# A change to a kernel

A Trainium2 kernel in raw Bass. Each change is traced through the code before it is run; then its result is given, and at the end why.

## The inputs

From the reference program:

~~~python
D_MODEL = 1024
BATCH = 1
SEQ = 512
DEPTH = 1
DEC_BATCH = 8
DEC_SEQ = 1
PAST_LEN = 4096
PAGE_SIZE = 128
W_SCONV = D_MODEL
K_SCONV = 3
W_CCONV = D_MODEL
K_CCONV = 31
D_IN_ALL = 3 * W_SCONV + 2 * W_CCONV + 2 * D_MODEL
N_EXPERTS = 64
TOP_K = 8
N_GROUPS = 8
TOPK_GROUPS = 4
D_EXPERT = D_MODEL // 4
D_SHARED = D_EXPERT
ROUTED_SCALE = 2.5
RMS_EPS = 1e-6
LN_EPS = 1e-5
kernel_name = "hybrid_gconv_conformer_moe_step"
_drawn_inputs = setup_inputs
def setup_inputs(seed: int = 0) -> dict:
    key = jax.random.key(seed)
    ks = list(jax.random.split(key, 40))
    nrm = lambda k, shape, s: jax.random.normal(k, shape, jnp.float32) * s
    L, D, E, F = DEPTH, D_MODEL, N_EXPERTS, D_EXPERT
    return {
        'x_prompt': nrm(ks[0], (BATCH, SEQ, D), 1.0),
        'x_sample': nrm(ks[1], (DEC_BATCH, DEC_SEQ, D), 1.0),
        'state_sconv': nrm(ks[2], (L, DEC_BATCH, K_SCONV - 1, W_SCONV), 1.0),
        'state_cconv': nrm(ks[3], (L, DEC_BATCH, K_CCONV - 1, W_CCONV), 0.5),
        'c_prompt': nrm(ks[4], (BATCH, D), 1.0),
        'c_sample': nrm(ks[5], (DEC_BATCH, D), 1.0),
        'w_ada': nrm(ks[6], (L, D, 6 * D), 0.5 * D ** -0.5),
        'b_ada': nrm(ks[7], (L, 6 * D), 0.02),
        'g_pre1': 1.0 + nrm(ks[8], (L, D), 0.02),
        'g_post1': 1.0 + nrm(ks[9], (L, D), 0.02),
        'g_pre2': 1.0 + nrm(ks[10], (L, D), 0.02),
        'g_post2': 1.0 + nrm(ks[11], (L, D), 0.02),
        'w_in': nrm(ks[12], (L, D, D_IN_ALL), D ** -0.5),
        'w_sconv': nrm(ks[13], (L, K_SCONV, W_SCONV), K_SCONV ** -0.5),
        'w_out_a': nrm(ks[14], (L, W_SCONV, D), W_SCONV ** -0.5),
        'w_cconv': nrm(ks[15], (L, K_CCONV, W_CCONV), K_CCONV ** -0.5),
        'b_cconv': nrm(ks[16], (L, W_CCONV), 0.02),
        'ln_g': 1.0 + nrm(ks[17], (L, W_CCONV), 0.02),
        'ln_b': nrm(ks[18], (L, W_CCONV), 0.02),
        'w_out_b': nrm(ks[19], (L, W_CCONV, D), W_CCONV ** -0.5),
        'b_out_b': nrm(ks[20], (L, D), 0.02),
        'w_o': nrm(ks[21], (L, D, D), D ** -0.5),
        'w_router': nrm(ks[22], (L, D, E), D ** -0.5),
        'e_bias': nrm(ks[23], (L, E), 0.01),
        'w1': nrm(ks[24], (L, E, D, F), D ** -0.5),
        'w3': nrm(ks[25], (L, E, D, F), D ** -0.5),
        'w2': nrm(ks[26], (L, E, F, D), F ** -0.5),
        'ws1': nrm(ks[27], (L, D, D_SHARED), D ** -0.5),
        'ws3': nrm(ks[28], (L, D, D_SHARED), D ** -0.5),
        'ws2': nrm(ks[29], (L, D_SHARED, D), D_SHARED ** -0.5),
    }
def setup_inputs(seed=0):
    import zlib
    import numpy as np
    out = dict(_drawn_inputs(seed))
    spreads = {}
    factors = {'g_post1': 3.122, 'g_post2': 8.0, 'ln_g': 5.758}
    for name, (base, spread) in spreads.items():
        noise = np.random.default_rng([zlib.crc32(name.encode()), seed]).standard_normal(out[name].shape)
        drawn = base * np.exp(spread * noise) if base else spread * noise
        out[name] = __import__('jax').numpy.asarray(drawn.astype(out[name].dtype))
    for name, factor in factors.items():
        out[name] = (out[name] * factor).astype(out[name].dtype)
    return out
~~~

## The kernel

This version passes the check below. Parts that the changes do not touch are left out, as marked.

~~~python
from contextlib import ExitStack
import concourse.bass as bass
from concourse import mybir
F32 = mybir.dt.float32
F32R = mybir.dt.float32r
F16 = mybir.dt.float16
I32 = mybir.dt.int32
U32 = mybir.dt.uint32
ALU = mybir.AluOpType
ACT = mybir.ActivationFunctionType
AX = mybir.AxisListType
ds = bass.ds
# ... lines 13 to 17 left out
def build_program(
    nc, x_prompt, x_sample, state_sconv, state_cconv, c_prompt, c_sample,
    w_ada, b_ada, g_pre1, g_post1, g_pre2, g_post2, w_in, w_sconv, w_out_a,
    w_cconv, b_cconv, ln_g, ln_b, w_out_b, b_out_b, w_o, w_router, e_bias,
    w1, w3, w2, ws1, ws3, ws2,
    y_prompt, y_sample, new_sconv_p, new_sconv_s, new_cconv_p, new_cconv_s,
):
# ... lines 25 to 27 left out
    T = NP + NS
    HT = T // 2
    C = D // P
    KS, KC = w_sconv.shape[1], w_cconv.shape[1]
    E, FE = w1.shape[1], w1.shape[3]
# ... lines 33 to 42 left out
    assert T % 2 == 0 and FT == 2 and C == 8 and LAST == NS and E == 64 and NP % P == 0
    h2_rows = nc.dram_tensor("h2_rows", (T, D), F32, kind="Internal").ap()
    y_rows = nc.dram_tensor("y_rows", (T * TOPK, D), F32, kind="Internal").ap()
    g2_rows = nc.dram_tensor("g2_rows", (NSEQ, D), F32, kind="Internal").ap()
    x1_dram = nc.dram_tensor("x1_dram", (T, D), F32, kind="Internal").ap()
    ctx = ExitStack()
    with ctx:
        def sb(name, shape, dt=F32):
            return ctx.enter_context(nc.sbuf_tensor(name, shape, dt))
        def sem(name):
            return ctx.enter_context(nc.semaphore(name))
        SLOT = 6144
        RING = 4
        R = C * T
        UNIT = C * P
        RAW0, SPLIT0, ROWS0 = 3 * R, 3 * R + 5 * UNIT, 3 * R + 9 * UNIT
        def parts(*sizes):
            with ExitStack() as inner:
                return [inner.enter_context(nc.sbuf_tensor(f"{n}", [P, size], dt)) for n, size, dt in sizes]
        DEEP = RING + 2
        w6 = parts(("w6", RING * SLOT + 2 * R + 2 * SLOT, F32))[0]
        slot_at = [s_ * SLOT + (2 * R if s_ >= RING else 0) for s_ in range(DEEP)]
# ... lines 65 to 72 stand in the diff
        def tiles(t):
            return t[:, :].rearrange("p (c t) -> p c t", c=C)
        h_hi, h_lo, va_hi = (tiles(t) for t in s_areas[0:3])
# ... lines 76 to 82 stand in the diff
               for a in [RAW0 + n * UNIT for n in range(5)] + [RAW5, RAW5 + UNIT]]
        NU = 7
        tT = rflat[:, 2 * R:3 * R].rearrange("p (c t) -> p c t", c=C)
        late_w = rflat[:, 2 * R:2 * R + 4 * UNIT].rearrange("p (k n) -> p k n", k=C)
        ada_k = [rflat[:, a:a + 2 * UNIT] for a in [2 * k * UNIT for k in range(6)] + [SPLIT0 + 2 * UNIT, RAW5]]
        arow = rflat[:, ROWS0:ROWS0 + 512]
        assert RAW5 + 2 * UNIT <= RING * SLOT
        def region(n):
            return act5[:, n * R:(n + 1) * R].rearrange("p (c t) -> p c t", c=C)
        xT, hT, cv, va, mT = (region(n) for n in range(5))
        gb = hT
        x_tok = cv.rearrange("p c t -> p (c t)")[:, 0:4 * D].rearrange("p (i d) -> p i d", i=4)
        va_flat = act5[:, 3 * R:4 * R]
        x_stok = va_flat[0:NS, 0:D]
        c_tok = va_flat[0:NSEQ, D:2 * D]
        vrow = va_flat[:, 2 * D:2 * D + P]
        wcrow = va_flat[0:124, 2 * D + P:2 * D + 3 * P].rearrange("p (a c) -> p a c", a=2)
        sarow = va_flat[:, 2 * D + 3 * P:2 * D + 4 * P]
        p2row = va_flat[0:C, 2 * D + 4 * P:2 * D + 5 * P]
        assert 2 * D + 5 * P <= R
        sbrow = act5[0:120, 4 * R:4 * R + 2 * D].rearrange("p (a d) -> p a d", a=2)
        o = 2 * R + SLOT
        x1tok = act5[:, o:o + TT * D].rearrange("p (i d) -> p i d", i=TT)
        hx = ring[:, 0, 4 * D:6 * D].rearrange("p (b d) -> p b d", b=2)
        hflat = act5[:, R:2 * R]
        yb = hflat[:, 2 * D:4 * D].rearrange("p (b d) -> p b d", b=2)
        xflat = act5[:, 0:R]
# ... lines 110 to 118 left out
        assert o <= 2 * D
# ... lines 120 to 125 left out
        assert o <= R
        def slot_part(s_, a, n):
            if s_ < RING:
                return ring[:, s_, a:a + n]
            a += (s_ - RING) * SLOT + 2 * R
# ... lines 131 to 153 left out
        eactT = parts(("eactT", 256, F32))[0][:, :].rearrange("p (f s) -> p f s", f=2)
# ... lines 155 to 158 left out
        stB = act5[:, 4 * R + 2 * D:4 * R + 2 * D + C * NS * (KC - 1)].rearrange("p (c n) -> p c n", c=C)
        assert 2 * D + C * NS * (KC - 1) <= R
# ... lines 161 to 170 left out
        scr = sb("scr", [P, 4, T])
        ain, acs, abs_, vv = (scr[:, n, :] for n in range(4))
        rs = sb("rs", [P, T])
        tail = sb("tail", [P, C, 48])
        sflat = scr[:, :, :].rearrange("p n t -> p (n t)")
        one_of = act5[:, 2 * R + SLOT:2 * R + 2 * SLOT]
# ... lines 177 to 180 left out
        assert TT * (NA + NB) <= SLOT
# ... lines 182 to 197 left out
        scT = parts(("scT", C * P // CG, F32))[0][:, :].rearrange("p (c s) -> p c s", c=C)
# ... lines 199 to 223 left out
        out_done = sem("out_done")
# ... lines 225 to 229 left out
        w_raw = [sem(f"w_raw_{s}") for s in range(NU)]
        items_used = sem("items_used")
        dve_step = sem("dve_step")
        pool_step = sem("pool_step")
        names = ("w_hi w_lo ada_row arow_done ada_T h_dve va_hi_act va_lo_pool h_lo_dve cv_lo_dve m_lo_dve sg_done ain_done acs_done abs_done glu_done ada2_done u_done v_done va_done "
# ... lines 235 to 238 left out
                 "lt_act score0_dve score_s_act mask_dve rank_pe idx_dve table_dve late_chain t_dve "
                 "g_done m_done m_chain t_cp stat_mm sqd idx_ab idx_mm hx_T hx_done "
                 "m_hi_dve aff_act gp_pe gm_dve early_dve early_pe last_pass_dve x1t_T x1t_done x1t_dve h2_dve oneE_dve sh_mm sh_ev sh_act "
                 "idx_pe xe_dve ex1 ex3 ex_sil ex_mul exA ea_act "
                 "ex_y ex_yd gcopy scopy passed yb_free es_dve es_pe "
                 "yacc fin_sq root_act fin_out").split()
        S = {n: sem(n) for n in names}
        rows_out = [sem(f"rows_out{b}") for b in range(2)]
        xg_in = [sem(f"xg_in{b}") for b in range(2)]
        y_out = [sem(f"y_out{b}") for b in range(2)]
        y_first_in = sem("y_first_in")
        y_last_in = [sem(f"y_last_in{b}") for b in range(TT - 1)]
        order = tuple(range(TT))
        tile_out = [sem(f"tile_out{b}") for b in range(3)]
        g2_out, g2_in = sem("g2_out"), sem("g2_in")
        bank_of = (6, 0, 2, 4, 6)
        smp_in = sem("smp_in")
        LA = 7
        def flat(ap):
            return ap.rearrange("p c t -> p (c t)")
        half = [(0, HT), (HT, T)]
        HALF = 2 * P
        part = {"A": (0, HALF), "B": (HALF, T)}
# ... lines 262 to 275 stand in the diff
        stat_no = {x: 2 + n for n, x in enumerate(stat_order)}
        square_no = {x: C + 1 + n for n, x in enumerate(square_order)}
        STATS = 1 + len(stat_order)
        root_no = {"A1": 1, "A2": 2, "B1": 3, "B2": 4}
        rs_no = {"A1": 3, "A2": 4, "B1": 5, "B2": 6}
        turn_no = {"A1": 1, "A2": C + 2, "B1": C + 3, "B2": 2 * C + 4}
        block = ctx.enter_context(nc.Block())
        @block.sync
        def _(sp):
            def w_src(t, col, n):
                return t[0, :, col:col + n].rearrange("(k p) n -> p k n", p=P)
            sp.dma_start(x_tok, x_prompt[0].rearrange("(i p) d -> p i d", p=P)).then_inc(x_in, 16)
            def passed():
                sp.sem_inc(S["passed"], 1)
            def input_weights(it, first=False):
                def ada_chunk(s):
                    chunk = it * 1024 + (s * 512 + 2 * D)
                    if not first:
                        chunk = sp.snap(chunk, min_val=2 * D, max_val=6 * D - 512)
                    sp.wait_ge(S["ada_row"], it * 2 + (s + 1))
# ... lines 296 to 298 left out
                for jj in range(2):
                    j = it * 2 + jj
                    for i, a in enumerate((4, 3, 0, 2, 1, 5, 6)):
                        if i == 5:
                            sp.wait_ge(S["ada_T"], 1)
                        sp.wait_ge(S["w_lo"], it * 14 + (NU * jj + i + 1))
                        passed()
                        sp.dma_start(raw[i], w_in[0, :, ds(j * P + a * D, P)].rearrange("(k p) n -> p k n", p=P)
                                     ).then_inc(w_raw[i], 16)
                        if first and jj == 0 and i == 0:
                            for k in range(C):
                                sp.dma_start(ada_k[k], w_ada[0, k * P:(k + 1) * P, 0:4 * 512]).then_inc(ada_in[k], 16)
                                if k == 3:
                                    st_rows = state_cconv.rearrange("l n k d -> (l n k) d").rearrange("(a r) d -> r a d", a=2)
                                    for r in (slice(0, 112), slice(112, 120)):
                                        sp.dma_start(sbrow[r], st_rows[r]).then_inc(st_in, 16)
                            sp.dma_start(ebias[:, :], e_bias.to_broadcast([P, E])).then_inc(late_in, 16)
                        if jj == 0 and i == 3:
                            ada_chunk(0)
                        if jj == 1 and i == 3:
                            ada_chunk(1)
            input_weights(0, True)
            with sp.Fori(1, C // 2) as it:
                input_weights(it)
            def up_weights(e, slot, both=((w1, 0), (w3, 1))):
                for w_, m in both:
                    sp.dma_start(w13[slot][:, m],
                                 w_[0, ds(e, 1), :, :].rearrange("a (p k) n -> p (a k n)", p=P)).then_inc(w_big[slot], 16)
# ... lines 327 to 349 stand in the diff
            up_weights(1, 2, ((w1, 0),))
            sp.wait_ge(rows_out[0], 16 * 3)
            sp.wait_ge(rows_out[1], 16 * 2)
            down_weights(5, 0)
            sp.wait_ge(S["idx_mm"], 1)
            up_weights(4, 5)
            down_weights(4, 5)
            sp.wait_ge(S["sh_mm"], 2 * FT)
            up_weights(5, 0)
            sp.wait_ge(S["table_dve"], 1)
            def refill(e, before, u):
                slot = (u + 1) % DEEP
                steps = sp.value_load(used_by[0:1, ds(before, 1)], min_val=1, max_val=STEPS)
                sp.wait_ge(S["ex3"], steps)
                passed()
                up_weights(e, slot)
                sp.wait_ge(S["ex_y"], steps + 1)
                passed()
                down_weights(e, slot)
            with sp.Fori(1, 4) as g:
# ... lines 370 to 432 left out
            sp.wait_ge(out_done, 16 * 6)
# ... lines 434 to 436 left out
        def _(pool):
# ... lines 438 to 445 left out
            pool.sem_inc(S["w_lo"], NU)
# ... lines 447 to 488 left out
            def split_lo(n, raw_slot, b):
                pool.wait_ge(S["w_hi"], n + 1)
                pool.tensor_tensor(wsplit[:, b, 1], raw[raw_slot], wsplit[:, b, 0], ALU.subtract).then_inc(S["w_lo"], 1)
# ... lines 492 to 502 left out
            with pool.Fori(0, C // 2) as it:
                for jj in range(2):
                    j = it * 2 + jj
                    for i in range(NU):
                        f = NU * jj + i
                        split_lo(it * 14 + (f + 2), (i + 2) % NU, f % 2)
                        if i == 3:
                            pool.wait_ge(S["acs_done"], j + 2)
                            pool.wait_ge(S["ain_done"], j + 2)
                            pool.wait_ge(S["v_done"], j + 1)
                            pool.tensor_tensor(up[:, KS - 1:], acs[:, 0:NP], ain[:, 0:NP], ALU.mult).then_inc(S["pool_chain"], 1)
                            pool.tensor_tensor(us[:, :, KS - 1], acs[:, NP:T], ain[:, NP:T], ALU.mult).then_inc(S["pool_chain"], 1)
                            pool.tensor_copy(us[:, :, 0:KS - 1],
                                             vecs[:, V_SA:V_SA + 128].rearrange("p (n k c) -> p n k c", n=NS, c=C)[:, :, :, ds(j, 1)]
                                             .rearrange("p n k c -> p n (k c)")).then_inc(S["pool_chain"], 1)
                            pool.wait_ge(S["pool_chain"], j * 4 + 3)
                            pool.tensor_copy(tail[:, ds(j, 1), 38:40].rearrange("p a n -> p (a n)"), up[:, NP:NP + 2]).then_inc(S["pool_chain"], 1)
                            pool.wait_ge(S["pool_chain"], j * 4 + 4)
                            pool.tensor_copy(tail[:, ds(j, 1), 40:48].rearrange("p a n -> p (a n)"), us[:, :, KS - 1]).then_inc(S["u_done"], 1)
                        if i == 5:
                            gated(j)
                        if jj == 1 and i in (2, 3, 4, 6):
                            with pool.If(it > C // 2 - 2):
                                for c in {2: (0, 1), 3: (2, 3), 4: (4, 5), 6: (6, 7)}[i]:
# ... lines 527 to 534 stand in the diff
                pool.wait_ge(S["sh_ev"], 2 * f + 2)
                pool.tensor_tensor(scr[:, 2 + f, :], sg[:, :], rs[:, :], ALU.mult).then_inc(S["sh_act"], 1)
            shared_gated(0)
            pool.wait_ge(rows_out[0], 16 * 3)
            pool.wait_ge(rows_out[1], 16 * 2)
            pool.wait_ge(S["idx_dve"], 2)
            pool.wait_ge(g2_out, 16)
            last_row, last_y = pool.alloc_register("last_row"), pool.alloc_register("last_y")
            pool.reg_mov(last_row, 4 * T - 1)
            pool.reg_mov(last_y, T * TOPK - 1)
            def wait_here():
                pool.sem_inc(S["passed"], 1)
            def gather(p, u):
                pool.tensor_copy(gidx[:, 4 * u:4 * u + 4], idxG[:, ds(p * 4, 4)]).then_inc(S["gcopy"], 1)
                pool.wait_ge(S["gcopy"], p + 1)
                wait_here()
                for g in range(4):
                    at = 4 * u + g
                    pool.indirect_dma_start(out=xgs[u][:, g * QR:(g + 1) * QR], out_offset=None,
                                            in_=h2_rows.rearrange("t (q d) -> (t q) d", q=4),
# ... lines 555 to 610 left out
        def _(act):
            def mark(ins, name):
                ins.then_inc(S[name], 1)
            def split_hi(raw_slot, b, loads):
                act.wait_ge(w_raw[raw_slot], loads)
                act.activation(wsplit[:, b, 0], raw[raw_slot], ACT.Copy).then_inc(S["w_hi"], 1)
# ... lines 617 to 637 left out
            mark(act.activation(xT[:, :, NP:T], ps[:, 5, 0:C * NS].rearrange("p (c s) -> p c s", c=C), ACT.Copy), "xs_act")
            act.wait_ge(S["cT_pe"], 1)
            act.wait_ge(consts, 12)
            mark(act.activation(scT[:, :, 0:NSEQ], ps[:, 4, 0:C * NSEQ].rearrange("p (c s) -> p c s", c=C), ACT.Copy), "cT_act")
            for c in range(C):
                act.wait_ge(S["xT_pe"], c + 1)
                mark(act.activation(xT[:, c, 0:NP], ps[:, c % 4, 0:NP], ACT.Copy), "xT_act")
# ... lines 645 to 649 left out
            mark(act.activation(rs[:, 0:3 * Q].rearrange("p (q n) -> p q n", q=3), ps[:, 1:4, 0:Q], ACT.Copy), "xrt_act")
            mark(act.activation(rs[:, 3 * Q:4 * Q], ps[:, 7, 0:Q], ACT.Copy), "xrt_act")
            W2 = NS * (KC - 1)
            for b in range(4):
                act.wait_ge(S["stB_pe"], b + 1)
                mark(act.activation(stB[:, 2 * b:2 * b + 2, :].rearrange("p c n -> p (c n)"), ps[:, 4 + b, 0:2 * W2],
                                    ACT.Copy), "stB_act")
            act.wait_ge(S["vecs_pe"], 1)
            mark(act.activation(vecs[:, 0:NV], ps[:, 1, 0:NV], ACT.Copy), "vecs_act")
            act.wait_ge(S["ada_row"], 1)
            mark(act.activation(arow, ps[:, 0, :], ACT.Copy), "arow_done")
            split_hi(1, 1, 16)
            for c in range(C):
# ... lines 663 to 668 left out
                mark(act.activation(h_hi[:, c, 0:NP], hT[:, c, 0:NP], ACT.Copy), "h_act")
            act.dma_start(new_cconv_s[0, :, 0:KC - 2, :], state_cconv[0, :, 1:KC - 1, :]).then_inc(out_done, 16)
            act.dma_start(new_sconv_s[0, :, 0:KS - 2, :], state_sconv[0, :, 1:KS - 1, :]).then_inc(out_done, 16)
            def va_split(c):
                act.wait_ge(S["va_done"], c + 2)
                act.activation(va_hi[:, c, :], va[:, c, :], ACT.Copy).then_inc(S["va_hi_act"], 1)
# ... lines 675 to 678 left out
            def ada_rows(row, before):
                act.wait_ge(S["ada_row"], row)
                act.wait_ge(S["ada_T"], before)
                act.activation(arow[:, 0:512], ps[:, 4, :], ACT.Copy).then_inc(S["arow_done"], 1)
            with act.Fori(0, C // 2) as it:
                for jj in range(2):
                    j = it * 2 + jj
                    for i in range(NU):
                        f = NU * jj + i
                        bank = 2 * (f % 2)
                        act.wait_ge(items_used, it * 14 + (f + 1))
                        split_hi((i + 2) % NU, f % 2, it * 32 + 16 * (jj + (i + 2) // NU + 1))
# ... lines 691 to 693 left out
                        elif i == 2:
                            act.wait_ge(S["u_done"], j + 1)
                            taken(lambda a, b: ain[:, a:b], ACT.Copy, bank, "ain_done")
                            act.wait_ge(S["glu_done"], j + 2)
                            act.activation(tail[:, ds(j, 1), 0:KC - 1].rearrange("p a n -> p (a n)"), glu[:, NP:NP + KC - 1], ACT.Copy)
                            act.activation(tail[:, ds(j, 1), KC - 1:KC - 1 + NS].rearrange("p a n -> p (a n)"),
                                           glus[:, :, KC - 1], ACT.Copy)
                        elif i == 3:
                            taken(lambda a, b: acs[:, a:b], ACT.Copy, bank, "acs_done")
                        elif i == 4:
                            act.wait_ge(S["va_done"], j + 1)
                            taken(lambda a, b: abs_[:, a:b], ACT.Copy, bank, "abs_done")
                        elif i == 5:
                            taken(lambda a, b: mT[:, ds(j, 1), a:b].rearrange("p c t -> p (c t)"), ACT.Sigmoid, bank, "g_done")
                        elif i == 6:
# ... lines 709 to 719 left out
            def next_unit(n):
                k = n - 56 + 2
                act.wait_ge(items_used, n + 1)
                split_hi(k % 4, n % 2, 16 * (8 + k // 4 + 1))
            def square(c):
                if c >= 4:
                    act.wait_ge(S["cen_dve"], 2 + max(1, c - 4))
                act.activation(scr[:, c % 4, :], cv[:, c, :], ACT.Square).then_inc(S["sqd"], 1)
# ... lines 728 to 749 left out
            next_unit(60)
            for j in range(2, 5):
                silu(j)
            next_unit(61)
            for j in range(5, C):
                silu(j)
            act.wait_ge(S["tails_pe"], 1)
            mark(act.activation(tailrows[:, :], ps[0:48, 6:8, :].rearrange("p b n -> p (b n)"), ACT.Copy), "tailrows_act")
            act.wait_ge(S["tails_pe"], 2)
            mark(act.activation(grow, ps[0:NSEQ, 4:6, :].rearrange("p b n -> p (b n)"), ACT.Copy), "tailrows_act")
            act.dma_start(wr, w_router[0].rearrange("(k p) e -> p k e", p=P)).then_inc(late_in, 16)
            act.wait_ge(S["tailrows_act"], 2)
            act.dma_start(g2_rows, grow).then_inc(g2_out, 16)
            act.dma_start(new_cconv_p[0, 0], tailrows[0:KC - 1, :]).then_inc(out_done, 16)
            act.dma_start(new_cconv_s[0, :, KC - 2, :], tailrows[KC - 1:KC - 1 + NS, :]).then_inc(out_done, 16)
            act.dma_start(new_sconv_p[0, 0], tailrows[38:40, :]).then_inc(out_done, 16)
            act.dma_start(new_sconv_s[0, :, KS - 2, :], tailrows[40:48, :]).then_inc(out_done, 16)
            for n in range(62, 72):
                next_unit(n)
            def split_ahead(n):
# ... lines 770 to 776 stand in the diff
                s, c = x.split()
                c, (a, b) = int(c), part[s[0]]
                if s[1] == "2":
                    act.wait_ge(S["x1_dve"], c + 1 + (C if s[0] == "B" else 0))
                if c >= 4:
                    act.wait_ge(S["stat_mm"], stat_no[f"{s} {c - 4}"])
                act.activation(scr[:, c % 4, a:b], (tT if s[1] == "1" else xT)[:, c, a:b], ACT.Square).then_inc(S["sqd"], 1)
            def root(s):
                n = quarter[s[0]]
                act.wait_ge(S["stat_mm"], stat_no[f"{s} {C - 1}"])
                mark(act.activation(sg[:, 0:n], ps[:, stat_bank[s], 0:n], ACT.Sqrt, bias=eps[:, 0:1]), "root_act")
            def root_rows(s):
                n, (a, b) = quarter[s[0]], part[s[0]]
                act.wait_ge(S["stat_mm"], stat_no[f"all {s}"])
                mark(act.activation(rs[:, a:b].rearrange("p (q t) -> p q t", q=4), ps[:, 4:8, 0:n], ACT.Copy), "lrt_act")
            for u in range(2 * C):
# ... lines 793 to 799 stand in the diff
                for x in squares_after[u]:
                    square_of(x)
                if u == 8:
# ... lines 803 to 811 stand in the diff
                act.activation(x1tok[:, i, :], ps[:, 1:3, :].rearrange("p b n -> p (b n)"), ACT.Copy).then_inc(S["x1t_done"], 1)
            def x1_out(i):
                act.wait_ge(S["x1t_done"], i + 1)
                act.dma_start(x1_dram[i * P:(i + 1) * P, :], x1tok[:, i, :]).then_inc(spill, 16)
            lt = scr[:, 0, :]
            def logits_rows(h):
                a, b = part[h]
                act.wait_ge(S["logits_pe"], "AB".index(h) + 1)
                mark(act.activation(lt[:, a:b], ps[:, 0, 0:wide[h]], ACT.Copy), "lt_act")
            root("B1")
            x1_rows(0)
            root_rows("B1")
            x1_out(0)
            for c in range(4):
                square_of(f"B2 {c}")
            x1_rows(1)
            for c in range(4, C):
                square_of(f"B2 {c}")
            root("B2")
            x1_out(1)
            logits_rows("A")
# ... lines 833 to 849 left out
            def h2_rows_out(i):
# ... lines 851 to 854 left out
                elif i == 4:
                    act.wait_ge(rows_out[0], 16 * 2)
                act.activation(t[0:n, :], ps[0:n, 4:6, :].rearrange("p b n -> p (b n)"), ACT.Copy).then_inc(S["hx_done"], 1)
# ... lines 858 to 865 left out
            def shared_value(f):
                act.wait_ge(S["sh_mm"], 2 * f + 2)
                act.activation(rs[:, 0:HALF], ps[:, 3 - 3 * f, HALF:2 * HALF], ACT.Copy)
                act.activation(rs[:, HALF:T], ps[:, 2, 0:T - HALF], ACT.Copy).then_inc(S["sh_ev"], 1)
# ... lines 870 to 878 left out
            def evict(p, u):
                act.wait_ge(S["ex_y"], p + 1)
                act.wait_ge(S["yb_free"], p + 1)
                act.activation(yb[:, 1 - u, :], ps[:, 4:6, :].rearrange("p b n -> p (b n)"), ACT.Copy).then_inc(S["ex_yd"], 1)
# ... lines 883 to 886 left out
            def one_pass(p, u):
                evict(p, u)
                for f in range(FT):
# ... lines 890 to 892 left out
                    act.activation(eactT[:, f, :], ps[:, 2 + f, 2 * P:3 * P], ACT.Copy).then_inc(S["ea_act"], 1)
# ... lines 894 to 904 left out
            for n in range(TT):
                rows, f = (P if order[n] < TT - 1 else LAST), bank_of[n]
                act.wait_ge(S["stat_mm"], STATS + n + 1)
                act.activation(sflat[0:rows, 0:D], ps[0:rows, f:f + 2, :].rearrange("p b n -> p (b n)"), ACT.Square,
# ... lines 909 to 912 left out
        def _(dve):
# ... lines 914 to 921 left out
            def bc(ap, n):
                return ap.unsqueeze(len(ap.shape)).to_broadcast(list(ap.shape) + [n])
# ... lines 924 to 930 left out
            tt(hT[:, :, NP:T], xT[:, :, NP:T], xT[:, :, NP:T], ALU.mult).then_inc(S["xsq_dve"], 1)
            for c in range(C):
                dve.wait_ge(S["xT_act"], c + 1)
                tt(hT[:, c, 0:NP], xT[:, c, 0:NP], xT[:, c, 0:NP], ALU.mult).then_inc(S["xsq_dve"], 1)
# ... lines 935 to 937 left out
            for c in range(C):
                link(tt(hT[:, c, :], xT[:, c, :], rs[:, :], ALU.mult), "xn_dve", wait=False)
# ... lines 940 to 962 left out
            with dve.Fori(0, C // 2) as it:
                for jj in range(2):
# ... lines 965 to 973 left out
                    dve.wait_ge(items_used, it * 14 + (NU * jj + 2))
# ... lines 975 to 987 left out
                    for k in range(2, KC):
# ... lines 989 to 992 left out
                        elif k == 6:
                            chain(dve.tensor_reduce(smp[:, 0, :], tmps[:, :, :], AX.X, ALU.add))
                        elif k == 8:
                            chain(ts(at(cv[:, ds(j, 1), NP:T]), smp[:, 0, :], vecs[:, ds(j + V_BC, 1)], None, ALU.add))
                        elif k == 16:
# ... lines 998 to 1000 left out
                        elif k in (18, 20):
# ... lines 1002 to 1004 left out
                        elif k == 22:
                            chain(tt(tmps[:, :, 0:KS], us[:, :, :], ws.to_broadcast([P, NS, KS]), ALU.mult))
                        elif k == 24:
                            dve.tensor_reduce(vv[:, NP:T], tmps[:, :, 0:KS], AX.X, ALU.add).then_inc(S["v_done"], 1)
                        elif k == 26 and jj == 1:
# ... lines 1010 to 1017 left out
                    assert n[0] == KA, n[0]
# ... lines 1019 to 1021 left out
            def merge_a(j):
                dve.wait_ge(items_used, 57 + j)
# ... lines 1024 to 1035 left out
            for c in range(1, C):
                dve.wait_ge(S["sqd"], c + 1)
                link(tt(sg[:, :], scr[:, 0, :] if c == 1 else sg[:, :], scr[:, c % 4, :], ALU.add), "cen_dve")
# ... lines 1039 to 1053 left out
            with dve.Fori(0, 2) as it:
                for jj in range(4):
                    j = it * 4 + jj
                    dve.wait_ge(items_used, it * 4 + (65 + jj))
# ... lines 1058 to 1066 left out
                    tt(m_lo[:, ds(j, 1), :].rearrange("p a t -> p (a t)"), mj, hj, ALU.subtract).then_inc(S["m_lo_dve"], 1)
# ... lines 1068 to 1077 left out
            def residual(h):
                a, b = part[h]
                e = min(b, NP)
                for c in range(C + 1):
                    if c < C:
                        stt(out=tT[:, c, a:e], in0=tT[:, c, a:e], scalar=ada[:, 2, c, 0:1], in1=rs[:, a:e],
                            op0=ALU.mult, op1=ALU.mult).then_inc(S["t_dve"], 1)
                    if c > 0:
                        dve.wait_ge(S["t_dve"], turn_no[h + "1"] + c)
                        tt(xT[:, c - 1, a:b], xT[:, c - 1, a:b], tT[:, c - 1, a:b], ALU.add).then_inc(S["x1_dve"], 1)
            turned_root("A1")
            residual("A")
            turned_root("A2")
            for c in range(C):
                link(tt(hT[:, c, 0:HALF], xT[:, c, 0:HALF], rs[:, 0:HALF], ALU.mult), "x1n_dve", wait=False)
# ... lines 1093 to 1095 left out
            turned_root("B1")
            link(tt(smp[:, :, :], tT[:, :, NP:T], ada[:, 2, :, 1:NSEQ], ALU.mult))
            link(tt(tT[:, :, NP:T], smp[:, :, :], rs[:, NP:T].unsqueeze(1).to_broadcast([P, C, NS]), ALU.mult))
            residual("B")
            turned_root("B2")
            link(tt(smp[:, :, :], xT[:, :, NP:T], rs[:, NP:T].unsqueeze(1).to_broadcast([P, C, NS]), ALU.mult))
            link(tt(smp[:, :, :], smp[:, :, :], s1[:, :, 1:NSEQ], ALU.mult))
            link(tt(hT[:, :, NP:T], smp[:, :, :], ada[:, 3, :, 1:NSEQ], ALU.add), "h2_s_dve")
            for c in range(C):
                link(tt(hT[:, c, HALF:NP], xT[:, c, HALF:NP], rs[:, HALF:NP], ALU.mult), "x1n_dve", wait=False)
# ... lines 1106 to 1211 left out
            link(ts(one64[0:1, :], beyond, RING - 1.5, 2.0 * R, ALU.is_gt, ALU.mult))
            link(ts(beyond, beyond, 1.0, float(SLOT), ALU.add, ALU.mult))
# ... lines 1214 to 1298 left out
        def _(pe):
# ... lines 1300 to 1318 left out
            def quarter_stat(bank, src, c):
                for q in range(CG):
                    ins = mm(ps[32 * q:32 * q + 32, bank, 0:Q], avg[:, 0:32], src[:, q * Q:(q + 1) * Q], start=(c == 0), stop=(c == C - 1))
# ... lines 1322 to 1370 left out
            def product(bank, w, src):
                for h, (a, b) in enumerate(half):
                    for k in range(C):
                        ins = mm(ps[:, bank + h, 0:HT], w[:, k, :], src[:, k, a:b], start=(k == 0), stop=(k == C - 1))
                return ins
            def split_product(n, b, bank, hi, lo):
                pe.wait_ge(S["w_lo"], n + NU + 1)
                for h, (p, q) in enumerate(half):
                    for k in range(C):
                        mm(ps[:, bank + h, 0:HT], wsplit[:, b, 0, k, :], hi[:, k, p:q], start=(k == 0), stop=False)
                        mm(ps[:, bank + h, 0:HT], wsplit[:, b, 0, k, :], lo[:, k, p:q], start=False, stop=False)
                        ins = mm(ps[:, bank + h, 0:HT], wsplit[:, b, 1, k, :], hi[:, k, p:q], start=False, stop=(k == C - 1))
                ins.then_inc(items_used, 1)
            def first_product(n, b, bank, hi, lo, hi_done, lo_done, apart=0):
                pe.wait_ge(S["w_lo"], n + NU + 1)
                def high(k):
                    pe.wait_ge(S[hi_done], k + 1)
                    for a in range(2):
                        for h, (p, q) in enumerate(half):
                            mm(ps[:, bank + h, 0:HT], wsplit[:, b, a, k, :], hi[:, k, p:q], start=(k == 0 and a == 0), stop=False)
                def low(k):
                    pe.wait_ge(S[lo_done], k + 1)
                    for h, (p, q) in enumerate(half):
                        ins = mm(ps[:, bank + h, 0:HT], wsplit[:, b, 0, k, :], lo[:, k, p:q], start=False, stop=(k == C - 1))
# ... lines 1395 to 1401 left out
                ins.then_inc(items_used, 1)
# ... lines 1403 to 1413 left out
            with pe.Fori(0, C // 2) as it:
                for jj in range(2):
                    j = it * 2 + jj
                    for i in range(NU):
                        f = NU * jj + i
                        if i < 2:
                            pe.wait_ge(S["g_done"], it * 4 + (2 * jj + i + 1))
                        elif i == 2:
# ... lines 1422 to 1427 left out
                        elif jj == 0 and i == 3:
                            pe.wait_ge(S["ada2_done"], it + 1)
                            ada_turn(0, it * 2 + 2)
                        elif jj == 0 and i == 6:
                            ada_chunk(it * 32 + 32, it * 2 + 2)
                        elif jj == 1 and i == 1:
# ... lines 1434 to 1442 left out
            for j in range(C):
# ... lines 1444 to 1451 left out
                elif j == 3:
                    pe.wait_ge(S["cen_dve"], 2 + C - 1)
                    mark(mean_of(6, sg), "stat_mm")
                elif j == 5:
# ... lines 1456 to 1468 left out
                    split_product(it * 4 + (64 + jj), jj % 2, 2 * (jj % 2), s_hi, cv_lo)
            pe.wait_ge(S["m_done"], 16)
            pe.wait_ge(S["tailrows_act"], 2)
            def to_all(s):
                n = quarter[s[0]]
                pe.wait_ge(S["t_dve"], turn_no[s])
                for q in range(CG):
                    ins = mm(ps[:, 4 + q, 0:n], pick[32 * q:32 * q + 32, :], sg[32 * q:32 * q + 32, 0:n],
                             start=True, stop=True)
                mark(ins, "stat_mm")
            def statistic(x):
                s, c = x.split()
                if s == "all":
                    to_all(c)
                    return
                n, at, c = quarter[s[0]], part[s[0]][0], int(c)
                pe.wait_ge(S["sqd"], square_no[x])
                for q in range(CG):
                    ins = mm(ps[32 * q:32 * q + 32, stat_bank[s], 0:n], avg[:, 0:32], scr[:, c % 4, at + q * n:at + (q + 1) * n],
                             start=(c == 0), stop=(c == C - 1))
# ... lines 1489 to 1497 stand in the diff
                    pe.wait_ge(S["t_cp"], u - 1)
                for k in range(C):
                    if u == 0:
                        pe.wait_ge(S["m_hi_dve"], k + 1)
                    mm(out, hi[:, k, :], m_hi[:, k, a:b], start=(k == 0), stop=False)
                    mm(out, lo[:, k, :], m_hi[:, k, a:b], start=False, stop=False)
                    if u == 0:
                        pe.wait_ge(S["m_lo_dve"], k + 1)
                    ins = mm(out, hi[:, k, :], m_lo[:, k, a:b], start=False, stop=(k == C - 1))
                ins.then_inc(items_used, 1)
            for u in range(2 * C):
                half_product(u)
                for x in stats_after[u]:
                    statistic(x)
            def x1_T(i):
                n = P if i < TT - 1 else LAST
                b = (1, 1, 6, 4, 1)[i]
                for c in range(C):
                    ins = tr(ps[0:n, b + c // 4, (c % 4) * P:(c % 4 + 1) * P], xT[:, c, i * P:i * P + n], ident[:, :])
                ins.then_inc(S["x1t_T"], 1)
            def logits(h):
                a, b = part[h]
                for k in range(C):
                    if h == "A":
                        pe.wait_ge(S["h2_dve"], k + 1)
                    elif k < C - 2:
# ... lines 1524 to 1529 left out
            def shared_up(f, m, h, k0=0, k1=C):
                w = ws13[:, m].rearrange("p (k n) -> p k n", k=C)[:, :, f * P:(f + 1) * P]
                a, b = part[h]
                at = HALF * m if h == "A" else 0
                bank = 3 - 3 * f if h == "A" else 1 + m
                for k in range(k0, k1):
                    ins = mm(ps[:, bank, at:at + b - a], w[:, k, :], hT[:, k, a:b], start=(k == 0), stop=(k == C - 1))
                if h == "B" and k1 == C:
                    ins.then_inc(S["sh_mm"], 1)
            pe.wait_ge(S["t_cp"], 16)
            x1_T(0)
            statistic("B1 7")
            statistic("all B1")
            pe.wait_ge(late_in, 32)
            pe.wait_ge(S["t_cp"], 17)
            logits("A")
            pe.wait_ge(S["x1t_done"], 1)
            x1_T(1)
            pe.wait_ge(w_late, 16 * C + 32)
            shared_up(0, 0, "A", 0, 4)
            for c in range(4):
                statistic(f"B2 {c}")
            shared_up(0, 0, "A", 4, C)
            for c in range(4, C):
                statistic(f"B2 {c}")
            statistic("all B2")
            pe.wait_ge(S["x1t_done"], 2)
            x1_T(4)
            pe.wait_ge(S["lrt_act"], 6)
            x1_T(2)
            x1_T(3)
# ... lines 1561 to 1567 stand in the diff
            for i in range(TT):
                n = P if i < TT - 1 else LAST
                ins = mm(ps[0:n, 6, i * E:(i + 1) * E], scr[:, 0, i * P:i * P + n], fold2, start=True, stop=True)
            mark(ins, "logits_pe")
            def h2_T(i):
                n = P if i < TT - 1 else LAST
                if i > 0:
                    pe.wait_ge(S["hx_done"], i)
                for c in range(C):
                    ins = tr(ps[0:n, 4 + c // 4, (c % 4) * P:(c % 4 + 1) * P], hT[:, c, i * P:i * P + n], ident[:, :])
# ... lines 1578 to 1584 stand in the diff
            shared_up(0, 0, "B", 4, C)
            pe.wait_ge(S["mask_dve"], 1)
            for i in range(TT):
                for q in range(i):
                    mm(ps[:, 6, i * E:(i + 1) * E], ones16[:, :], mask16[:, q, :], start=(q == 0), stop=False)
                mm(ps[:, 6, i * E:(i + 1) * E], upper[:, :], mask16[:, i, :], start=(i == 0), stop=True)
            for i in range(TT):
                ins = mm(ps[:, 6, RE:RE + E], ones16[:, :], mask16[:, i, :], start=(i == 0), stop=(i == TT - 1))
            mark(ins, "rank_pe")
            h2_T(3)
            shared_up(0, 1, "B")
            h2_T(4)
            shared_up(1, 0, "A")
            for i in range(TT):
                pe.wait_ge(S["idx_ab"], i + 1)
                for k in range(TOPK):
                    ins = mm(ps[:, 7, 0:2 * JOBS], oneA[:, i, k // 2, :, k % 2],
                             oneB[:, i, k // 2, :, :, k % 2].rearrange("p a n -> p (a n)"), start=(i == 0 and k == 0),
                             stop=(i == TT - 1 and k == TOPK - 1))
            ins.then_inc(S["idx_mm"], 1)
# ... lines 1605 to 1614 left out
            shared_up(1, 1, "A")
            pe.wait_ge(S["sh_ev"], 1)
            shared_up(1, 0, "B")
            pe.wait_ge(S["sh_ev"], 2)
            shared_up(1, 1, "B")
# ... lines 1620 to 1682 left out
            def shared_down(n):
                i, f = order[n], bank_of[n]
                rows = P if i < TT - 1 else LAST
                for h in range(2):
                    for k in range(FT):
                        mm(ps[0:rows, f + h, :], scr[:, 2 + k, i * P:i * P + rows], ws2_in[k][:, h * 512:(h + 1) * 512],
# ... lines 1689 to 1710 left out
            def gated_rows(n, h, src):
                i, f = order[n], bank_of[n]
                for c in range(2):
                    for b in range(4):
                        part, n = src[i][0] if b < src[i][0][1] else src[i][1]
# ... lines 1716 to 1742 left out
_INS = ['x_prompt', 'x_sample', 'state_sconv', 'state_cconv', 'c_prompt', 'c_sample', 'w_ada', 'b_ada',
        'g_pre1', 'g_post1', 'g_pre2', 'g_post2', 'w_in', 'w_sconv', 'w_out_a', 'w_cconv', 'b_cconv', 'ln_g', 'ln_b',
        'w_out_b', 'b_out_b', 'w_o', 'w_router', 'e_bias', 'w1', 'w3', 'w2', 'ws1', 'ws3', 'ws2']
def kernel(**inputs):
# ... lines 1747 to 1762 left out
    return tuple(r.results[0][f"out_{i}_dram"] for i in range(len(shapes)))
~~~

## The check

Each version is built for the chip and then run in the instruction-level simulator with its race detector on. The run must end, and the outputs must be finite and agree with the reference within bounds. A version can fail by a data race, a semaphore race, a deadlock, NaN or inf, wrong values, a read of memory that it has not written, or a refusal by the build. The simulator fills memory that was never written with NaN and refuses most reads of bytes that still belong to an earlier tile.

## Change 1, to the kernel above

~~~diff
--- before.py
+++ after.py
@@ -65,8 +65,7 @@
         s_areas = parts(("h_s_hi", R, F32R), ("h_lo_m_hi", R, F32R), ("va_hi", R, F32R), ("rawpad", 5 * UNIT, F32),
                         ("wsplit", 4 * UNIT, F32R))
         ring = sb("ring", [P, RING, SLOT])
-        w3_hi, w3_lo = (t[:, :].rearrange("p (k n) -> p k n", k=C) for t in parts(
-            ("before_w3", 2 * R + SLOT, F32), ("w3_hi", UNIT, F32R), ("w3_lo", UNIT, F32R))[1:3])
+        kept = parts(("before_kept", 2 * R, F32), ("kept", 12 * UNIT, F32R))[1][:, :].rearrange("p (b a k n) -> p b a k n", b=6, a=2, k=C)
         x_areas = parts(("xpad", 2 * R, F32), ("cv_lo", R, F32R), ("va_lo", R, F32R), ("m_lo", R, F32R))
         xe = parts(("before_xe", R + D, F32), ("xe", D, F32))[1][:, :].rearrange("p (c s) -> p c s", c=C)
         act5 = sb("act5", [P, 5 * R])
@@ -76,7 +75,8 @@
         s_hi, m_hi = h_hi, h_lo
         cv_lo, va_lo, m_lo = (tiles(t) for t in x_areas[1:4])
         wsplit = s_areas[4][:, :].rearrange("p (b a k n) -> p b a k n", b=2, a=2, k=C)
-        w_turn = [(wsplit[:, b, 0], wsplit[:, b, 1]) for b in range(2)] + [(w3_hi, w3_lo)]
+        w_kept = [(t[:, b, 0], t[:, b, 1]) for t, n in ((wsplit, 2), (kept, 6)) for b in range(n)]
+        assert 12 * UNIT <= 2 * SLOT
         rflat = ring[:, :, :].rearrange("p s n -> p (s n)")
         RAW5 = ROWS0 + 512
         raw = [rflat[:, a:a + UNIT].rearrange("p (k n) -> p k n", k=C)
@@ -262,14 +262,13 @@
         wide = {"A": HALF, "B": T - HALF}
         quarter = {"A": HALF // 4, "B": (T - HALF) // 4}
         stat_bank = {"A1": 6, "A2": 4, "B1": 3, "B2": 4}
-        stats_after = {0: [], 8: ["A1 7"], 9: ["B1 0", "all A1"], 10: ["B1 1"], 11: ["B1 2", "A2 0", "A2 1"],
-                       12: ["B1 3", "A2 2", "A2 3", "A2 4"], 13: ["B1 4", "A2 5", "A2 6", "A2 7"], 14: ["B1 5", "all A2"], 15: ["B1 6"]}
+        stats_after = {0: [], 8: ["A1 7"], 9: ["B1 0", "all A1"], 10: ["B1 1"], 11: ["B1 2", "A2 0", "A2 1", "A2 2", "A2 3"],
+                       12: ["B1 3", "A2 4", "A2 5", "A2 6", "A2 7"], 13: ["B1 4", "all A2"], 14: ["B1 5"], 15: ["B1 6"]}
         for u in range(1, C):
             stats_after[u] = [f"A1 {u - 1}"]
         squares_after = {u: [f"A1 {u}"] if u < C else [f"B1 {u - C}"] for u in range(2 * C)}
-        squares_after[10] += ["A2 0", "A2 1"]
-        squares_after[11] += ["A2 2", "A2 3", "A2 4"]
-        squares_after[12] += ["A2 5", "A2 6", "A2 7"]
+        squares_after[10] += [f"A2 {c}" for c in range(4)]
+        squares_after[11] += [f"A2 {c}" for c in range(4, C)]
         last_stats = ["B1 7", "all B1"] + [f"B2 {c}" for c in range(C)] + ["all B2"]
         stat_order = [x for u in range(2 * C) for x in stats_after[u]] + last_stats
         square_order = [x for u in range(2 * C) for x in squares_after[u]] + [f"B2 {c}" for c in range(C)]
@@ -327,23 +326,23 @@
             def down_weights(e, slot):
                 sp.dma_start(w2raw[slot],
                              w2[0, ds(e, 1), :, :].rearrange("a (p k) n -> p (a k) n", p=P)).then_inc(w2_in[slot], 16)
-            for k in range(4 * C):
-                w = (w_out_a, w_out_b, w_o, w_o)[k // C]
+            for k in range(3 * C):
+                w = (w_out_a, w_out_b, w_o)[k // C]
                 sp.wait_ge(S["w_lo"], 56 + k + (1 if k < 4 else 4))
                 sp.dma_start(raw[k % 4], w_src(w, k % C * P, P)).then_inc(w_raw[k % 4], 16)
                 if k in (20, 21):
                     sp.wait_ge(items_used, 72)
                     sp.dma_start(ws13[:, k - 20].rearrange("p (k n) -> p k n", k=C), w_src((ws1, ws3)[k - 20], 0, FE)).then_inc(w_late, 16)
-                elif k in (23, 25):
-                    up_weights(3, 4, (((w1, 0), (w3, 1))[(k - 23) // 2],))
-                elif k == 27:
-                    down_weights(3, 4)
-            sp.wait_ge(items_used, 88)
+            sp.wait_ge(S["w_lo"], 80 + NU)
+            up_weights(1, 2, ((w3, 1),))
+            sp.wait_ge(items_used, 72 + C + 2)
             sp.wait_ge(out_done, 16 * 6)
             up_weights(2, 3)
             down_weights(2, 3)
-            up_weights(1, 2, ((w3, 1),))
             down_weights(1, 2)
+            sp.wait_ge(items_used, 72 + C + 5)
+            up_weights(3, 4)
+            down_weights(3, 4)
             sp.wait_ge(S["x1_dve"], 2 * C)
             up_weights(0, 1)
             down_weights(0, 1)
@@ -527,8 +526,10 @@
                                     va_rest(c)
             for n in range(58, 72):
                 split_lo(n, (n - 56) % 4, n % 2)
-            for n in range(72, 88):
-                hi, lo = w_turn[(n - 72) % 3]
+            for n in range(72, 80):
+                hi, lo = w_kept[n - 72]
+                if n == 73:
+                    pool.wait_ge(S["m_lo_dve"], C)
                 pool.wait_ge(S["w_hi"], n + 1)
                 pool.tensor_tensor(lo, raw[(n - 56) % 4], hi, ALU.subtract).then_inc(S["w_lo"], 1)
             def shared_gated(f):
@@ -770,7 +771,7 @@
                 act.wait_ge(items_used, max(72, n - 2))
                 k = n - 56
                 act.wait_ge(w_raw[k % 4], 16 * (8 + k // 4 + 1))
-                act.activation(w_turn[(n - 72) % 3][0], raw[k % 4], ACT.Copy).then_inc(S["w_hi"], 1)
+                act.activation(w_kept[n - 72][0], raw[k % 4], ACT.Copy).then_inc(S["w_hi"], 1)
             split_ahead(74)
             preload(ACT.Sqrt)
             def square_of(x):
@@ -793,7 +794,7 @@
                 j, h = u % C, "AB"[u // C]
                 a, b = part[h]
                 act.wait_ge(items_used, 73 + u)
-                if u < 2 * C - 3:
+                if u < C - 3:
                     split_ahead(75 + u)
                 act.activation(tT[:, j, a:b], ps[:, u % 3, 0:wide[h]], ACT.Copy).then_inc(S["t_cp"], 1)
                 act.wait_ge(S["t_cp"], u + 2)
@@ -803,9 +804,9 @@
                     root("A1")
                 elif u == 9:
                     root_rows("A1")
+                elif u == 12:
+                    root("A2")
                 elif u == 13:
-                    root("A2")
-                elif u == 14:
                     root_rows("A2")
             def x1_rows(i):
                 act.wait_ge(S["x1t_T"], i + 1)
@@ -1489,9 +1490,10 @@
                 mark(ins, "stat_mm")
             def half_product(u):
                 a, b = part["AB"[u // C]]
-                hi, lo = w_turn[u % 3]
+                hi, lo = w_kept[u % C]
                 out = ps[:, u % 3, 0:b - a]
-                pe.wait_ge(S["w_lo"], 72 + u + NU + 1)
+                if u < C:
+                    pe.wait_ge(S["w_lo"], 72 + u + NU + 1)
                 if u == 1:
                     pe.wait_ge(S["m_done"], 17)
                 if u >= 3:
@@ -1561,7 +1563,7 @@
             pe.wait_ge(S["h2_s_dve"], 1)
             pe.wait_ge(S["lt_act"], 1)
             logits("B")
-            shared_up(0, 1, "A", 0, 4)
+            shared_up(0, 1, "A", 0, 1)
             pe.wait_ge(S["lt_act"], 2)
             pe.wait_ge(S["x1t_dve"], 2)
             pe.wait_ge(S["p2_dve"], 3)
@@ -1578,7 +1580,7 @@
                 ins.then_inc(S["hx_T"], 1)
             pe.wait_ge(S["x1t_dve"], TT - 2)
             h2_T(0)
-            shared_up(0, 1, "A", 4, C)
+            shared_up(0, 1, "A", 1, C)
             h2_T(1)
             shared_up(0, 0, "B", 0, 4)
             h2_T(2)
~~~

### Trace

**Step 1. The hunks in order.**
- Allocation: `w3_hi/w3_lo` go; `kept` (12*UNIT, F32R) appears after a pad of 2*R.
- `w_kept`: eight hi/lo pairs, two in `wsplit` and six in `kept`.
- `stats_after`, `squares_after`: the A2 squares and statistics move earlier.
- SP: 24 loads in place of 32; waits before the slot 2, 3 and 4 refills change.
- Pool: units 72..79 only, with a wait on `m_lo_dve` at n == 73.
- ACT: `split_ahead` writes `w_kept[n - 72][0]`, called while u < 5; root("A2") moves to u 12, its rows to u 13.
- PE: `w_kept[u % C]`, with the w_lo wait only for u < 8; `shared_up(0, 1, "A")` is cut at k = 1 instead of 4 (bank 3).

**Step 2. Addresses.** C = 8 and T = 520, so R = 4160; UNIT = 1024; SLOT = 6144. `parts` closes its inner stack, so each call overlays what is allocated next. After `ring`, the calls for `kept`, `x_areas` and `xe` and then `act5` all begin at one base. In floats from that base:
- cv and cv_lo 8320..12480; va and va_lo 12480..16640; mT and m_lo 16640..20800.
- kept b0 8320..10368, b1 ..12416, b2 ..14464, b3 ..16512, b4 16512..18560, b5 18560..20608.

The old w3 pair lay at 14464..16512, short of m_lo. The new assert, `12 * UNIT <= 2 * SLOT` (12288 <= 12288), compares with the slots only. Pairs b4 and b5 lie over m_lo. Whether that is harmful depends on when m_lo is last read.

**Step 3. Pairs over cv and va.** `split_ahead(74)` waits `items_used` ≥ 72, so every product through unit 71 has finished, cv_lo and va_lo readers among them. b0 to b3 stay below 16640. On the printed lines the PE readers are finished before these writes; some DVE lines are left out.

**Step 4. Pairs over m_lo.** Does any product still need m_lo when units 78 and 79 are split? `half_product` runs `mm(out, hi[:, k, :], m_lo[:, k, a:b], ...)` for every k and every u from 0 to 15.

ACT at u = 0 waits items_used ≥ 73 and splits 75. At u = 3 it waits items_used ≥ 76 and calls `split_ahead(78)`, whose own wait is also 76. That writes `w_kept[6][0]`, kept b4 hi, at 16512..17536. m_lo tile 0 is 16640..17160 and tile 1 begins at 17160, so both are hit. Items 76 says that u = 0..3 are finished and nothing about u = 4.

PE at u = 4 waits w_lo ≥ 72+4+8 = 84, which means unit 76's low part, and t_cp ≥ 3. Neither is produced after unit 78's split. It then reads m_lo[:, 0, 0:256], at 16640..16896. The ACT write and the PE read have no order between them.

Pool's low part of unit 78 goes to 17536..18560, and waits only for w_hi ≥ 79. Unit 79 takes 18560..20608, with its high part issued by ACT at u = 4.

**Step 5. Does the new Pool wait cover it?** `pool.wait_ge(S["m_lo_dve"], C)` orders Pool after DVE's writes of m_lo. It says nothing of PE's reads, and it is on Pool, while the ACT writes take no such wait. The suspicion stands. Even on a schedule where the accesses happen not to meet, u = 8..15 read m_lo after w_o bytes have replaced nearly all of it, so the B half has wrong low parts.

**Step 6. SP counts.** Pool starts w_lo with NU, so unit 79 finishes it at 87, equal to `80 + NU`. The last load k = 23 is unit 79, as ACT and Pool expect. Slot 2's w3 part, ring 14336..16384, overlaps raw buffers in 12480..16576; w_lo 87 says that they are consumed. Slot 3 (ring 18432..24576) and slot 2's w2 part overlap wsplit 17600..21696, last read at u = 8 and 9; items 82 covers both. Slot 4 (base 8320..14464) covers b0..b2, last read at u = 12; items 85 is exactly that. These waits hold and form no cycle in the printed lines.

**Step 7. Moved statistics.** Squares A2 0..3 come at trip 10, into scr 0..3, part A. A2 4 at trip 11 waits for statistic A2 0, which PE does after u = 11; PE got there on t_cp ≥ 10 and B1 2, whose square came at trip 10. Squares A2 4..7 are then consumed after u = 12, and root("A2") at trip 12 waits for A2 7. PE issues all A2 after u = 13, where ACT's root_rows waits. Index tables are computed from the same lists, so the counts follow. No deadlock appears. DVE's elided waits in `turned_root` cannot be checked.

**Step 8. The shared_up cut.** k = 0 starts the group on bank 3, columns 256 up, and k = 1..7 continues. Between the two calls the printed PE work uses banks 6 and 4..5, with logits at bank 0, so no start in bank 3 clears the written bits. PSUM page of the Trainium skill: a first_mm clears the whole bank's bits in the quadrants written; none falls here.

**Step 9. Weighing.** The fault met first is ACT's write of unit 78 into kept b4 while PE's u = 4 product reads m_lo tiles 0 and 1. No semaphore orders the two, and the detector is on, so a data race should be reported before the outputs are compared. Wrong values, from the overwritten m_lo in the B half, rank second. The forecast is a data race.

Verdict before the run: it fails with a data race (chance of passing: 4 in 100).

### Result

The version failed with a data race.

~~~text
RaceCondition: Single-core race (core 0)
WRITE(kept) without proper synchronization with prior op READ(m_lo) which is PE instruction #3824, but this WRITE is only synchronized with PE instructions through #3817.
Prior Instruction I-5943 :  PE Matmult out=[dt.float32@ps_set+512:[[4096, 128], [1, 256]]] in=[dt.float32r@m_lo_set:[[4160, 128], [1, 256]], dt.float32r@kept_set+4096:[[12288, 128], [1, 128]]] start_tensor_calc=False stop_tensor_calc=False tile_size=(128, 128) tile_position=(0, 0) 
Current Instruction I-2073 : ACT Activation wait:S[w_raw_2]>=224 out=[dt.float32r@kept_set+8192:[[12288, 128], [1, 1024]]] in=[dt.float32@ring_set+14528:[[24576, 128], [1, 1024]], 0, 1, 0] func=ActivationFunctionType.Copy  update:S[w_hi]++1
~~~

## Trying a fix

Step 4 found this. `kept_set+8192` is pair b4's high part, written by ACT for unit 78 from `raw[2]`; PE #3824 is the u = 4 read of `m_lo` tile 0. Only four pairs fit below `m_lo`; the other two need other space, not a wait.

~~~diff
--- before.py
+++ after.py
@@ -63,8 +63,8 @@
         w6 = parts(("w6", RING * SLOT + 2 * R + 2 * SLOT, F32))[0]
         slot_at = [s_ * SLOT + (2 * R if s_ >= RING else 0) for s_ in range(DEEP)]
-        s_areas = parts(("h_s_hi", R, F32R), ("h_lo_m_hi", R, F32R), ("va_hi", R, F32R), ("rawpad", 5 * UNIT, F32),
-                        ("wsplit", 4 * UNIT, F32R))
+        s_areas = parts(("h_s_hi", R, F32R), ("h_lo_m_hi", R, F32R), ("va_hi", R, F32R), ("rawpad", 5 * UNIT, F32R),
+                        ("wsplit", 4 * UNIT, F32R), ("rowspad", 512, F32), ("raw56", 2 * UNIT, F32R))
         ring = sb("ring", [P, RING, SLOT])
-        kept = parts(("before_kept", 2 * R, F32), ("kept", 12 * UNIT, F32R))[1][:, :].rearrange("p (b a k n) -> p b a k n", b=6, a=2, k=C)
+        kept = parts(("before_kept", 2 * R, F32), ("kept", 8 * UNIT, F32R))[1][:, :].rearrange("p (b a k n) -> p b a k n", b=4, a=2, k=C)
         x_areas = parts(("xpad", 2 * R, F32), ("cv_lo", R, F32R), ("va_lo", R, F32R), ("m_lo", R, F32R))
         xe = parts(("before_xe", R + D, F32), ("xe", D, F32))[1][:, :].rearrange("p (c s) -> p c s", c=C)
@@ -76,6 +76,9 @@
         cv_lo, va_lo, m_lo = (tiles(t) for t in x_areas[1:4])
         wsplit = s_areas[4][:, :].rearrange("p (b a k n) -> p b a k n", b=2, a=2, k=C)
-        w_kept = [(t[:, b, 0], t[:, b, 1]) for t, n in ((wsplit, 2), (kept, 6)) for b in range(n)]
-        assert 12 * UNIT <= 2 * SLOT
+        raw04 = s_areas[3][:, :].rearrange("p (b k n) -> p b k n", b=5, k=C)
+        raw56 = s_areas[6][:, :].rearrange("p (b k n) -> p b k n", b=2, k=C)
+        w_kept = [(wsplit[:, b, 0], wsplit[:, b, 1]) for b in range(2)] + [(raw56[:, 0], raw56[:, 1])]
+        w_kept += [(kept[:, b, 0], kept[:, b, 1]) for b in range(4)] + [(raw04[:, 4], raw04[:, 0])]
+        assert 8 * UNIT <= 2 * R
         rflat = ring[:, :, :].rearrange("p s n -> p (s n)")
         RAW5 = ROWS0 + 512
@@ -336,13 +339,13 @@
             sp.wait_ge(S["w_lo"], 80 + NU)
             up_weights(1, 2, ((w3, 1),))
-            sp.wait_ge(items_used, 72 + C + 2)
+            sp.wait_ge(items_used, 72 + C + 3)
             sp.wait_ge(out_done, 16 * 6)
             up_weights(2, 3)
             down_weights(2, 3)
-            down_weights(1, 2)
-            sp.wait_ge(items_used, 72 + C + 5)
+            sp.wait_ge(items_used, 72 + C + 6)
             up_weights(3, 4)
             down_weights(3, 4)
             sp.wait_ge(S["x1_dve"], 2 * C)
+            down_weights(1, 2)
             up_weights(0, 1)
             down_weights(0, 1)
@@ -531,4 +534,6 @@
                 if n == 73:
                     pool.wait_ge(S["m_lo_dve"], C)
+                if n == 79:
+                    pool.wait_ge(S["w_lo"], 77 + NU)
                 pool.wait_ge(S["w_hi"], n + 1)
                 pool.tensor_tensor(lo, raw[(n - 56) % 4], hi, ALU.subtract).then_inc(S["w_lo"], 1)
@@ -773,4 +778,6 @@
                 act.wait_ge(w_raw[k % 4], 16 * (8 + k // 4 + 1))
                 act.activation(w_kept[n - 72][0], raw[k % 4], ACT.Copy).then_inc(S["w_hi"], 1)
+            act.wait_ge(out_done, 16 * 6)
+            act.wait_ge(g2_out, 16)
             split_ahead(74)
             preload(ACT.Sqrt)
~~~

Four pairs end at 16512, below `m_lo` at 16640. Unit 74 takes raw buffers 5 and 6; unit 79 takes 4 and 0, the latter after unit 76. SP counts 83 and 86 cover slots 3 and 4; slot 2's w2 follows `x1_dve`. Left-out users of the idle buffers are the risk: `tailrows` likely lies there, hence the ACT waits. A pass is the likelier outcome. Chance of passing: 73 in 100.

The patched version passed the check.

The pass confirms the placement: `kept` ends below `m_lo`, so this cures the fault, though no chip run was made. The patch gives up some overlap: slots 3 and 4 wait one product more, and `down_weights(1, 2)` follows `x1_dve`. The ACT waits on `out_done` and `g2_out` guess at left-out lines and may add unneeded order. No run tested them, or Pool's `w_lo` wait, alone.

## Why change 1 failed

The rule, from the message and the code: a write must be ordered after earlier reads of the same bytes, and bytes still to be read later need a place of their own. Before the change, the earlier w3 pair was safe because it ended at 16512, short of `m_lo`. A chip would be harmed too (not run): by the code, products u = 6..15 read `m_lo` after weight bytes have replaced part of it, and from u = 7 on nearly all of it.

The trace in hindsight. The forecast before the first run was right. Step 4 decided it, on step 2's addresses.

Step 8 is false in "Between the two calls the printed PE work uses banks 6 and 4..5, with logits at bank 0": `logits("B")` is issued before the first call, so only banks 6 and 4..5 are used between them.

Step 5 understates the damage: PE at u = 6 waits for unit 78's low part, so u = 6 and 7 of half A also read overwritten `m_lo`. In the patched version nothing is written there.

Step 3 leaned on left-out DVE lines, and step 7 left `turned_root` open; the run of the patched version raised nothing there.

To carry over. When a buffer that overlays others by a pad is enlarged or moved, compare its range with that of every tensor over the same bytes that is still to be read; here the assert compared it only with the weight slots.
